# Two-layer hybrid trunk: attention, linear recurrence and gated feed-forward blocks

A Trainium2 kernel in Tile, and a series of changes to it. Each change is traced through the code, then its result is given.

Weights other than `w_gates` stream from HBM through `landing` tiles; the Scalar engine casts each to a float32r `hi`, the Vector engine subtracts to get `lo`, and TensorE accumulates the hi and lo products in PSUM. `half` hands the weights out in the sequence of `order`, while `parts` and `landing` rotate over fixed numbers of slots. In `ffn`, each `unit` computes gate and up columns into eight banks, with a seven-product scheme for the chunks in `seven`, combines the banks in `sums` and the closing sums, applies SiLU, and turns the hidden block through a tile `turned` of tag `one`. Most units defer the moves out of `turned` into `tail`, from which the next unit's `load_seven` calls pop them. Tile supplies semaphores and slots; TensorE keeps program order, while `follow`, `behind` and `ahead` add scheduling edges among casts, rests and sums.

## The inputs

The reference program's inputs, by name, type and shape:

~~~text
x: float32 [1, 256, 2048]
norm_mix: float32 [2, 2048]
norm_ffn: float32 [2, 2048]
attn_w_qkv: float32 [1, 2048, 3072]
attn_q_gain: float32 [1, 128]
attn_k_gain: float32 [1, 128]
attn_w_o: float32 [1, 2048, 2048]
rnn_w_in: float32 [1, 2048, 4096]
rnn_conv_w: float32 [1, 4, 2048]
rnn_conv_b: float32 [1, 2048]
rnn_w_a: float32 [1, 2, 8, 256, 256]
rnn_b_a: float32 [1, 2, 2048]
rnn_w_i: float32 [1, 2, 8, 256, 256]
rnn_b_i: float32 [1, 2, 2048]
rnn_lambda: float32 [1, 2, 2048]
rnn_w_out: float32 [1, 2048, 2048]
ffn_w_gate: float32 [2, 2048, 5632]
ffn_w_up: float32 [2, 2048, 5632]
ffn_w_down: float32 [2, 5632, 2048]
~~~

## The kernel

This version passes the check below.

~~~python
from contextlib import ExitStack
from functools import partial
import numpy as np
import concourse.bacc as bacc
import concourse.bass as bass
import concourse.tile as tile
from concourse import mybir
from concourse._compat import with_exitstack
from concourse.bass_utils import run_bass_kernel_spmd
F32 = mybir.dt.float32
F32R = mybir.dt.float32r
AF = mybir.ActivationFunctionType
ALU = mybir.AluOpType
AX = mybir.AxisListType
P = 128
S = 256
D = 2048
KT = D // P
NQ = 16
NKV = 4
GROUP = NQ // NKV
NBLK = 8
DFF = 5632
PARTS = [8, 8, 8, 8, 12]
UNIT = 4
SEVEN = (0, 1, 2, 4, 5, 6)
FEWER = {0: (0, 5, 6), 1: (4, 5, 6), 2: (1, 4, 5, 6)}
HALF = 8
CHUNK = HALF * P
WIDE = 512
RING = 5
MORE = 2
RAWS = 3
SCRATCH = 8192
NW = D // WIDE
COMMON = {"ssq", "nm", "nr", "rsq_s"}
EPS = 1e-6
LRU_C = 8.0
GRID_W = 64
WARM = 10
FIRST = 41
ONES = 2
NORM = 9
SPREAD = 26
ROTATE = (6, 10, 14, 18)
KEYS = (46, 49, 52, 55)
USUAL = (17, 22, 18, 9, 9)
EARLY = (32, 31, 30, 28, 26, 24)
LATE = ((10, 23, 15, 13, 9), (5, 18, 17, 9, 5))
GATE_BUFS = 4
FRONT = 5
WHEN = (18, 25, 32, 39, 42, 46, 50, 54, 58, 60, 62, 64, 66, 70, 74)
WHEN_FIRST = (37, 40, 44, 48, 51, 54, 58, 61, 63, 65, 67, 69, 71, 75, 79)
WHEN_LAST = (5, 9, 13, 17, 19, 20, 21, 24, 24, 25, 26, 27, 33, 39, 39)
PK = {}
_o = 0
for _n, _w in (
    ("norm_mix", 32), ("gains", 2), ("norm_ffn", 32), ("conv_w", 64), ("conv_b", 16),
    ("b_a", 32), ("b_i", 32), ("lam", 32),
):
    PK[_n] = _o
    _o += _w
PKW = _o
PK0 = 34
AXES = [64 * a + 32 * h + f for h in range(2) for a in range(2) for f in range(32)]
@with_exitstack
def trunk(ctx, tc, w, out):
    nc = tc.nc
    act, dve, pool, pe, sync = nc.scalar, nc.vector, nc.gpsimd, nc.tensor, nc.sync
    cst = ctx.enter_context(tc.tile_pool(name="cst", bufs=1))
    wp = ctx.enter_context(tc.tile_pool(name="wp", bufs=3))
    xp = ctx.enter_context(tc.tile_pool(name="xp", bufs=16))
    tp = ctx.enter_context(tc.tile_pool(name="tp", bufs=2))
    scope = [tp]
    ps_a = ctx.enter_context(tc.tile_pool(name="ps_a", bufs=4, space=bass.MemoryType.PSUM))
    ps_m = ctx.enter_context(tc.tile_pool(name="ps_m", bufs=4, space=bass.MemoryType.PSUM))
    uid = [0]
    def nm(s):
        uid[0] += 1
        return f"{s}_{uid[0]}"
    def tmp(tag, shape=(P, S), dt=F32, bufs=2):
        pl = tp if tag in COMMON else scope[-1]
        return pl.tile(list(shape), dt, tag=tag, name=nm(tag), bufs=bufs)
    newest = {}
    def follow(i, j):
        tc.add_manual_dep(
            i.ins, j.ins.name,
            mybir.DependencyInfo(mybir.DependencyClass.NoSync, mybir.DependencyReason.DATA),
            reason="order",
        )
    ring, held, ft, ahead, tail, parted = [0], [], [], [], [], []
    def parts(shape):
        n = ring[0] = (ring[0] + 1) % (RING + MORE)
        if ft and n >= RING:
            return [scope[-1].tile(shape, F32R, tag="x" + t, name=nm(t), bufs=MORE) for t in ("hi", "lo")]
        return [wp.tile(shape, F32R, tag=t, name=nm(t), bufs=RING) for t in ("hi", "lo")]
    used = [0]
    def landing(shape):
        n = used[0] = (used[0] + 1) % (RING + RAWS)
        if ft and n >= RING:
            return scope[-1].tile(shape, F32, tag="xraw", name=nm("raw"), bufs=RAWS)
        return wp.tile(shape, F32, tag="raw", name=nm("raw"), bufs=RING)
    def behind(key, i):
        if key in newest:
            follow(i, newest[key])
        newest[key] = i
        for rule in [rule for rule in ahead if key == rule[2]]:
            rule[0] -= 1
            if rule[0] == 0:
                follow(i, rule[1])
                ahead.remove(rule)
    def load_half(src, pieces=1, then=None, transfers=1):
        raw = landing([P, CHUNK])
        hi, lo = parts([P, CHUNK])
        n = src.shape[1]
        for i in range(0, n, n // transfers):
            to = raw.rearrange("p (a b) -> p a b", a=n)[:, i : i + n // transfers, :]
            newest["load"] = sync.dma_start(out=to, in_=src[:, i : i + n // transfers, :])
        for i in range(pieces):
            sl = slice(i * CHUNK // pieces, (i + 1) * CHUNK // pieces)
            if i == pieces - 1 and then:
                then()
            behind("cast", act.copy(hi[:, sl], raw[:, sl]))
            behind("rest", dve.tensor_tensor(lo[:, sl], raw[:, sl], hi[:, sl].bitcast(F32), ALU.subtract))
        for rule in held:
            rule[0] -= 1
            if rule[0] < 0:
                follow(newest[rule[1]], rule[2])
        return hi, lo
    def load_seven(srcs, soon):
        raw = [landing([P, 2, WIDE]) for _ in range(2)]
        for r, src in zip(raw, srcs):
            sync.dma_start(out=r, in_=src)
        (b11, b21), (t1, b22) = ([r[:, j, :] for j in range(2)] for r in raw)
        got = {}
        def two(src, names):
            hi, lo = parts([P, 2, WIDE])
            behind("cast", act.copy(hi, src))
            behind("rest", dve.tensor_tensor(lo, src, hi[:].bitcast(F32), ALU.subtract))
            for j, name in enumerate(names):
                got[name] = hi[:, j, :], lo[:, j, :]
        def combine(o, x, y, op, hi, lo):
            behind("rest", dve.tensor_tensor(o, x, y, op))
            behind("cast", act.copy(hi, o))
            return lambda: behind("rest", dve.tensor_tensor(lo, o, hi.bitcast(F32), ALU.subtract))
        if soon:
            behind("rest", dve.tensor_tensor(t1, b11, t1, ALU.add))
        else:
            pool.dma_start(out=t1, in_=b11, accum_op=ALU.add)
        two(raw[0], ("b11", "b21"))
        two(raw[1], ("t1", "b22"))
        if tail:
            tail.pop(0)()
        one = [tmp(t, (P, WIDE), F32R) for t in ("ohi", "olo")]
        hi, lo = parts([P, 2, WIDE])
        got["t2"] = tuple(one)
        got["t3"], got["t4"] = ((hi[:, j, :], lo[:, j, :]) for j in range(2))
        t2 = b22
        rests = [
            combine(t2, t1, b22, ALU.add, *got["t2"]),
            combine(b11, t2, b11, ALU.subtract, *got["t3"]),
            combine(b21, t2, b21, ALU.add, *got["t4"]),
        ]
        while parted:
            follow(parted.pop(), newest["cast"])
        for rest in rests:
            rest()
        return got
    def halves(src):
        return [src[:, a : a + HALF, :] for a in range(0, KT, HALF)]
    def pairs(src):
        return [src[c] for c in range(src.shape[0])]
    def out_order(src, late=1):
        groups = [pairs(src[g]) for g in range(NW)]
        return sum([g[:-late] for g in groups[:2]] + [g[-late:] for g in groups[:2]] + groups[2:], [])
    def ffn_plan():
        at = np.cumsum([0] + PARTS) // UNIT
        plan = [("unit", i) for i in range(at[1])]
        for p in range(len(PARTS) - 1):
            for n, i in enumerate(range(at[p + 1], at[p + 2])):
                plan.append(("unit", i))
                plan += [("down", (p, g)) for g in range(2 * n, min(2 * n + 2, NW))]
        return plan
    def ffn_order(l):
        seq = []
        for what, i in ffn_plan():
            if what == "down":
                seq += pairs(w[f"w_down{l}_{i[0]}"][i[1]])
                continue
            both = [(w[f"w_gate{l}"][i, c], w[f"w_up{l}"][i, c]) for c in range(KT // 2)]
            seq += sum(([b] if c in (FEWER.get(i, SEVEN)) else list(b) for c, b in enumerate(both)), [])
        return seq + out_order(w[f"w_down{l}_{len(PARTS) - 1}"], UNIT // 2)
    order = [w["w_k"][i] for i in range(2 * KT // 4)]
    order += pairs(w["w_v"][0]) + sum((halves(w["w_q"][h]) for h in range(NQ)), [])
    order += out_order(w["w_o"]) + ffn_order(0)
    for b in range(-1, NBLK):
        xin = range(2 * b + 2, 2 * b + 4) if b + 1 < NBLK else []
        yin = range(KT + 2 * b, KT + 2 * b + 2) if b >= 0 else []
        both = [halves(w["w_in"][c]) for c in (*xin, *yin)]
        order += sum(zip(*both), ()) if b < 0 else sum(both, [])
    order += out_order(w["w_out"]) + ffn_order(1)
    taken = [0]
    def half():
        n = taken[0]
        taken[0] += 1
        if n == 0:
            return load_half(order[n], 2, first_x, 2)
        if n < KT // 2 and n % 2 == 0:
            load_x(2 * n, 4)
        if n == KT // 2 - 2:
            load_tables()
        got = load_seven(order[n], all(isinstance(o, bass.AP) for o in order[n - 3 : n])) if isinstance(order[n], tuple) else load_half(order[n], 2 if n == 1 else 1)
        g = n - KT // 2 - 1
        if 0 <= g < NW:
            sl = slice(g * WIDE, (g + 1) * WIDE)
            follow(sync.dma_start(out=x_tm[:, :, sl], in_=w["xt"][:, :, sl]), newest["load"])
        g -= 1
        if 0 < g <= NW:
            follow(newest["cast"], newest["square"])
        if 0 <= g < NW:
            token_squares(g)
        return got
    def narrow():
        hi, lo = half()
        return [(hi[:, i * P : (i + 1) * P], lo[:, i * P : (i + 1) * P]) for i in range(HALF)]
    clock = [0]
    waiting = []
    def later(delay, fn):
        waiting.append((clock[0] + delay, fn))
    def step():
        clock[0] += 1
        due = [i for i, (t, _) in enumerate(waiting) if t <= clock[0]]
        if due:
            waiting.pop(due[0])[1]()
    def flush():
        while waiting:
            waiting.pop(0)[1]()
    def new_acc():
        return ps_a.tile([P, 2 * S], F32, tag="acc", name=nm("acc"))
    TURNED = ((0, 0), (0, 1), (1, 1), (1, 0))
    def blocks(acc, wt, xs, k0, total=KT):
        for i in range(0, len(wt), 2):
            last = k0 + i + 2 == total
            for n, (j, part) in enumerate(TURNED):
                k, w, stop = k0 + i + j, wt[i + j][part], last and n == 3
                if part:
                    pe.matmul(acc[:, S:], w, xs[k][:, :S], start=False, stop=stop)
                else:
                    pe.matmul(acc, w, xs[k], start=(k == 0), stop=stop)
                if n % 2:
                    step()
    def project(xs):
        acc = new_acc()
        for k0 in range(0, len(xs), HALF):
            blocks(acc, narrow(), xs, k0, len(xs))
        return acc
    def three(o, hi, lo, x, start, stop):
        pe.matmul(o, hi, x[:, :S], start=start, stop=False)
        pe.matmul(o, hi, x[:, S:], start=False, stop=False)
        pe.matmul(o, lo, x[:, :S], start=False, stop=stop)
    def project_both(xs):
        banks = [new_acc() for _ in range(2)]
        for k0 in range(0, KT, HALF):
            wts = [narrow() for _ in banks]
            for i in range(0, HALF, HALF // 2):
                for bank, wt in zip(banks, wts):
                    blocks(bank, wt[i : i + HALF // 2], xs, k0 + i)
        return banks
    def block(xs, k, a):
        return tuple(xs[k][:, s + a * P : s + (a + 1) * P] for s in (0, S))
    def product(o, x, wt, start, stop):
        (xh, xl), (wh, wl) = x, wt
        pe.matmul(o, xh, wh, start=start, stop=False)
        pe.matmul(o, xl, wh, start=False, stop=False)
        step()
        pe.matmul(o, xh, wl, start=False, stop=stop)
        step()
    def wide(accs, xs, k0, total, fresh=None):
        hi, lo = half()
        fresh = fresh or (k0 == 0, k0 == 0)
        for n in range(4):
            j, a = (n % 2, n // 2) if k0 + 2 == total else (n // 2, n % 2)
            part = [t[:, j * WIDE : (j + 1) * WIDE] for t in (hi, lo)]
            product(accs[a], block(xs, k0 + j, a), part, j == 0 and fresh[a], k0 + j == total - 1)
    def wide_project(xs, total, bank=new_acc):
        accs = [bank() for _ in range(2)]
        for k0 in range(0, total, 2):
            wide(accs, xs, k0, total)
        return accs
    def add_residual(g, accs, norm, store=False, scale=None):
        for a in range(2):
            o = x_tm[:, a, g * WIDE : (g + 1) * WIDE]
            if scale is None:
                dve.tensor_tensor(o, o, accs[a], ALU.add)
            else:
                dve.scalar_tensor_tensor(o, accs[a], scale[:, a : a + 1], o, ALU.mult, ALU.add)
            if store:
                sync.dma_start(out=out[:, a, g * WIDE : (g + 1) * WIDE], in_=o)
        if norm is not None:
            norm.add(g)
    def groups(xs, total, ready, between, done):
        front = [[new_acc() for _ in range(2)] for _ in range(2)]
        for accs in front:
            for k0 in range(0, ready, 2):
                wide(accs, xs, k0, total)
        between()
        for g in range(NW):
            for k0 in range(ready, total, 2) if g < 2 else ():
                wide(front[g], xs, k0, total)
            done(g, front[g] if g < 2 else wide_project(xs, total))
    def output(xs, norm, close):
        def between():
            flush()
            close()
        groups(xs, KT, KT - 2, between, partial(add_residual, norm=norm))
    def evac(acc, tag):
        t = tmp(tag, bufs=4)
        act.copy(t, acc[:, S:])
        dve.tensor_tensor(t, acc[:, :S], t, ALU.add)
        return t
    def split(dst, src, eng=dve):
        (eng.copy if eng is act else eng.tensor_copy)(dst[:, :S], src)
        newest["split"] = dve.tensor_tensor(dst[:, S:], src, dst[:, :S].bitcast(F32), ALU.subtract)
    x_tm = cst.tile([P, 2, D], F32, tag="x", name="x")
    ident = cst.tile([P, P], F32, tag="ident", name="ident")
    pk = cst.tile([P, PKW], F32, tag="pk", name="pk")
    at = ctx.enter_context(ExitStack())
    ap = at.enter_context(tc.tile_pool(name="ap", bufs=2))
    scope.append(ap)
    xq = [ap.tile([P, 4, S], F32, tag=f"xq{k}", name=f"xq{k}", bufs=1) for k in range(KT // 4)]
    cn = ap.tile([P, 2 * S], F32, tag="cn", name="cn", bufs=1)
    ones = cst.tile([P, P], F32, tag="ones", name="ones")
    act.dma_start(out=pk[:, :PK0], in_=w["pk"][:, :PK0])
    pool.memset(ones, 1.0)
    idle = ps_m.tile([P, P], F32, tag="pm", name=nm("pm"))
    for i in range(WARM):
        pe.matmul(idle, ones, ones, start=True, stop=True)
    rope_c, rope_s = cn[:, :S], cn[:, S:]
    def col(name, i):
        o = PK[name] + i
        return pk[:, o : o + 1]
    def turn_blocks(src, engines, own=None, spread=None):
        turned = tmp("one", (P, 2, WIDE), bufs=1)
        own = tmp("two", (P, 2, WIDE), bufs=1) if own is None else own
        dve.transpose(turned, src)
        t = own.rearrange("p a (b c) -> p (a b) c", c=S)
        def move(i):
            of = turned[32 * i : 32 * i + 32].rearrange("p a (k j c) -> p k a j c", k=4, j=4)
            for j in range(4):
                to = t[32 * j : 32 * j + 32].rearrange("p k (a i c) -> p k a i c", a=2, i=4)
                eng = engines[(4 * i + j) % len(engines)]
                m = (eng.copy if eng is act else eng.tensor_copy)(to[:, :, :, i, :], of[:, :, :, j, :])
                if spread is not None:
                    behind("cast", m)
        for i in range(4):
            move(i) if spread is None else spread.append(partial(move, i))
        return t
    class Norm:
        def __init__(self, gname, gofs):
            self.g = (gname, gofs)
            self.xs = []
            self.ss = tmp("ssq", (P, 2, NW))
            self.forms = {}
        def scale(self, src):
            k = len(self.xs)
            g = col(self.g[0], self.g[1] + k)
            t = xp.tile([P, 2 * S], F32R, tag="xg", name=nm("xg"), bufs=16)
            newest["xh"] = act.activation(t[:, :S], src, AF.Copy, scale=g)
            newest["xl"] = dve.scalar_tensor_tensor(
                t[:, S:], src, g, t[:, :S].bitcast(F32), ALU.mult, ALU.subtract
            )
            self.xs.append(t)
        def square(self, g, a):
            sq = tmp("nsq" if not ft else "form", (P, WIDE), bufs=1 if not ft else 2)
            o = x_tm[:, a, g * WIDE : (g + 1) * WIDE]
            return act.activation(sq, o, AF.Square, accum_out=self.ss[:, a, g : g + 1])
        def add(self, g):
            for a in range(2):
                self.square(g, a)
            if g == NW - 1:
                self.finish()
            self.turn(g, (act, pool) if g < NW - 1 else (dve, act, dve, pool))
            if g == NW - 1 and self.g[0] == "norm_mix":
                held.extend([[4, "cast", newest["xh"]], [4, "rest", newest["xl"]]])
        def turn(self, g, engines):
            t = turn_blocks(x_tm[:, :, g * WIDE : (g + 1) * WIDE], engines)
            for k in range(4):
                self.scale(t[:, k, :])
            for i in range(2):
                if self.g[0] == "norm_ffn" and 2 * g + i in SEVEN:
                    self.form(2 * g + i, t[:, 2 * i : 2 * i + 2, :])
        def form(self, c, src):
            v, t = (tmp("form", (P, 2 * S)).rearrange("p (a b) -> p a b", a=n) for n in (2, 4))
            for j in range(2):
                act.activation(v[:, j, :], src[:, j, :], AF.Copy, scale=col(self.g[0], self.g[1] + 2 * c + j))
            (a11, a21), (a12, a22) = ([v[:, j, a * P : (a + 1) * P] for a in range(2)] for j in range(2))
            for i, x, y, op in (
                (0, a21, a22, ALU.subtract), (1, a11, a21, ALU.subtract),
                (2, t[:, 0, :], a11, ALU.subtract), (3, a12, t[:, 2, :], ALU.add),
            ):
                pool.tensor_tensor(t[:, i, :], x, y, op)
            hi, lo = (tmp(f"f{n}", (P, 4, P), F32R, bufs=len(SEVEN)) for n in "hl")
            act.copy(hi, t)
            dve.tensor_tensor(lo, t, hi[:].bitcast(F32), ALU.subtract)
            self.forms[c] = [(hi[:, i, :], lo[:, i, :]) for i in range(4)]
        def mean(self):
            ms = tmp("nm", (P, 2))
            dve.tensor_reduce(ms, self.ss, AX.X, ALU.add)
            return ms
        def finish(self):
            ms = self.mean()
            dve.tensor_scalar(ms, ms, 1.0 / D, EPS, ALU.mult, ALU.add)
            self.r = rsqrt(ms, "nr")
        def spread(self):
            dg, pst = tmp("dg", bufs=1), ps_m.tile([P, 2 * S], F32, tag="pm", name=nm("pm"))
            for a in range(2):
                sl = slice(a * P, a * P + P)
                dve.tensor_scalar(dg[:, sl], ident, self.r[:, a : a + 1], None, ALU.mult)
                pe.matmul(pst[:, sl], ones, dg[:, sl], start=True, stop=True)
            self.row = tmp("row", bufs=1)
            act.copy(self.row, pst[:, :S])
    def rsqrt(v, tag):
        shape = v.shape
        r = tmp(tag, shape)
        t = tmp("rsq_t" if shape[1] == S else "rsq_s", shape)
        table_act(t, v, AF.Ln)
        table_act(r, t, AF.Exp, scale=-0.5)
        dve.tensor_tensor(t, v, r, ALU.mult)
        dve.scalar_tensor_tensor(t, t, -0.5, r, ALU.mult, ALU.mult)
        dve.scalar_tensor_tensor(r, t, 1.5, r, ALU.add, ALU.mult)
        return r
    prev = [None]
    def table_op(i):
        if prev[0] is not None:
            follow(i, prev[0])
        prev[0] = i
    def table_act(*a, **k):
        table_op(act.activation(*a, **k))
    def ln_exp_tables():
        table_op(act.preload_act_table_set("natural_log_exp_and_others"))
    sync.dma_start(out=xq[0][:, :2, :], in_=w["x"][:, :2, :])
    ln_exp_tables()
    n0 = Norm("norm_mix", 0)
    def load_x(k0, n):
        a = k0 % 4
        sync.dma_start(out=xq[k0 // 4][:, a : a + n, :], in_=w["x"][:, k0 : k0 + n, :])
        for k in range(k0, k0 + n):
            n0.scale(xq[k // 4][:, k % 4, :])
    def first_x():
        for k in range(2):
            n0.scale(xq[0][:, k, :])
        follow(newest["xh"], newest["cast"])
        load_x(2, 2)
    eb = ap.tile([P, S], F32, tag="eb", name="eb", bufs=1)
    ebt = ap.tile([P, 2], F32, tag="ebt", name="ebt", bufs=1)
    gq = ap.tile([P, 1], F32, tag="gq", name="gq", bufs=1)
    rope = []
    r_t = []
    def token_squares(g):
        for a in range(2):
            newest["square"] = n0.square(g, a)
            follow(newest["square"], newest["cast"])
    def load_tables():
        sync.dma_start(out=cn, in_=w["cn"][:, : 2 * S])
        sync.dma_start(out=ident, in_=w["cn"][:, 2 * S :])
        dve.tensor_scalar(gq, col("gains", 0), float(P) ** -0.5, None, ALU.mult)
        tabs = [ap.tile([P, S], F32, tag=f"rope{k}", name=f"rope{k}", bufs=1) for k in range(2)]
        for t, src in zip(tabs, (rope_c, rope_s)):
            act.activation(t, src, AF.Copy, scale=gq)
        for src in (rope_c, rope_s):
            act.activation(src, src, AF.Copy, scale=col("gains", 1))
        rope.extend([tabs, (rope_c, rope_s)])
    def first_rms():
        ms = n0.mean()
        dve.tensor_scalar(ebt, ms, EPS / D, EPS * EPS, ALU.mult, ALU.add)
        dg = eb
        for a in range(2):
            dve.tensor_scalar(dg[:, a * P : (a + 1) * P], ident, ebt[:, a : a + 1], None, ALU.mult)
        dve.tensor_scalar(ms, ms, 1.0 / D, EPS, ALU.mult, ALU.add)
        r_t.append(rsqrt(ms, "rt0"))
        keys_values()
        def over_tokens():
            pst = ps_m.tile([P, 2 * S], F32, tag="pm", name=nm("pm"))
            for a in range(2):
                sl = slice(a * P, a * P + P)
                pe.matmul(pst[:, sl], ones, dg[:, sl], start=True, stop=True)
            act.copy(eb, pst[:, :S])
        later(ONES, over_tokens)
    k_acc = [new_acc() for _ in range(NKV)]
    for i in range(2 * KT // 4):
        wt = narrow()
        for k in (0, 2):
            for j in range(2):
                blocks(k_acc[2 * (i % 2) + j], wt[4 * j + k : 4 * j + k + 2], n0.xs, 4 * (i // 2) + k)
    later(FIRST, first_rms)
    def rope_sum(y, tabs, dst, eng=pool):
        c, s = tabs
        b = tmp("hb")
        for i in range(2):
            j = 1 - i
            eng.tensor_tensor(b[64 * j : 64 * j + 64], y[64 * i : 64 * i + 64], s[64 * i : 64 * i + 64], ALU.mult)
        eng.tensor_tensor(dst, y, c, ALU.mult)
        eng.tensor_tensor(dst, dst, b, ALU.add)
    def key(h, acc):
        y = evac(acc, "hy")
        sq = tmp("hsq" if h < 2 else "hq")
        pair = tmp("pr", (P, 2, S)) if h % 2 == 0 else None
        kf.extend([pair[:, i, :] for i in range(2)] if pair is not None else [])
        def rotate():
            act.activation(sq, y, AF.Square)
            rope_sum(y, rope[1], kf[h], dve)
        def stage():
            pst = ps_m.tile([P, 2 * S], F32, tag="pm", name=nm("pm"))
            pe.matmul(pst[:, :S], ones, sq, start=True, stop=True)
            v = tmp("fg")
            dve.scalar_tensor_tensor(v, pst[:, :S], 1.0 / P, eb, ALU.mult, ALU.add)
            dve.tensor_tensor(kf[h], kf[h], rsqrt(v, "fu"), ALU.mult)
            split(kT[h], kf[h])
        later(ROTATE[h], rotate)
        later(KEYS[h], stage)
    kf = []
    kT, vt, v_all = [], [], []
    def keys_values():
        kv = [ap.tile([P, 2, 2 * S], F32R, tag=f"xq{k}", name=f"kv{k}", bufs=1) for k in range(KT // 4)]
        kT.extend(kv[h // 2][:, h % 2, :] for h in range(NKV))
        v_all.extend(t.rearrange("p h (a b d) -> p a b h d", a=2, b=2) for t in kv[2:])
        vt.extend(v_all[h // 2][:, :, :, h % 2, :] for h in range(NKV))
    for h in range(NKV):
        key(h, k_acc[h])
    for a, acc in enumerate(wide_project(n0.xs, KT)):
        r = r_t[0][:, a : a + 1]
        for src, v in zip(acc.rearrange("p (t h d) -> t p h d", t=2, h=2), v_all):
            act.activation(v[:, 0, a], src, AF.Copy, scale=r)
            dve.scalar_tensor_tensor(v[:, 1, a], src, r, v[:, 0, a].bitcast(F32), ALU.mult, ALU.subtract)
    sync.dma_start(out=pk[:, PK0:], in_=w["pk"][:, PK0:])
    def attend(h, acc, dst):
        late = h >= NQ - 1
        eng = dve if late else pool
        d_sum, d_sc, d_turn, d_val, d_split = LATE[h - NQ] if h >= NQ - 2 else USUAL
        if h < len(EARLY):
            d_sc = EARLY[h]
        g = h // GROUP
        y = evac(acc, "hy")
        q = tmp("hq")
        rope_sum(y, rope[0], q, eng)
        qs = tmp("qs", (P, 2 * S), F32R)
        ms = tmp("ms", (P, 2))
        factor = []
        def sums():
            yt = ps_m.tile([P, 2, P], F32, tag="pm", name=nm("pm"))
            for a in range(2):
                pe.transpose(yt[:, a, :], y[:, a * P : (a + 1) * P], ident)
            for a in range(2):
                act.activation(yt[:, a, :], yt[:, a, :], AF.Square, accum_out=ms[:, a : a + 1])
            v = tmp("hv2", (P, 2))
            dve.scalar_tensor_tensor(v, ms, 1.0 / P, ebt, ALU.mult, ALU.add)
            factor.append(rsqrt(v, "hf2"))
        def scores():
            sc = ps_m.tile([P, 2, S], F32, tag="pm", name=nm("pm"))
            for a in range(2):
                three(sc[:, a, :], qs[:, a * P : (a + 1) * P], qs[:, S + a * P : S + (a + 1) * P], kT[g], True, True)
            f = factor.pop()
            mx = tmp("mx", (P, 2))
            dve.tensor_reduce(mx, sc, AX.X, ALU.max, negate=True)
            ahead.append([4, dve.tensor_tensor(mx, mx, f, ALU.mult), "rest"])
            pr = tmp("pr", (P, 2, S))
            sm = tmp("sm", (P, 2))
            for a in range(2):
                o = slice(a, a + 1)
                table_act(pr[:, a, :], sc[:, a, :], AF.Exp, bias=mx[:, o], scale=f[:, o], accum_out=sm[:, o])
            rs = tmp("rs", (P, 2))
            ahead.append([5, dve.reciprocal(rs, sm), "rest"])
            for a in range(2):
                divided = act.activation(pr[:, a, :], pr[:, a, :], AF.Copy, scale=rs[:, a : a + 1])
            ahead.append([5, divided, "cast"])
            def turn():
                pt = ps_m.tile([P, 2, S], F32, tag="pm", name=nm("pm"))
                for b in range(2):
                    for a in range(2):
                        pe.transpose(pt[:, b, a * P : (a + 1) * P], pr[:, a, b * P : (b + 1) * P], ident)
                pT = tmp("pT", (P, 2, 2 * S), F32R)
                ahead.append([4, act.copy(pT[:, :, :S], pt), "cast"])
                rest = dve.tensor_tensor(pT[:, :, S:], pt, pT[:, :, :S].bitcast(F32), ALU.subtract)
                ahead.append([4, rest, "rest"])
                def values():
                    po = ps_m.tile([P, 2 * S], F32, tag="pm", name=nm("pm"))
                    for b in range(2):
                        three(po[:, :S], vt[g][:, 0, b, :], vt[g][:, 1, b, :], pT[:, b, :], b == 0, b == 1)
                    split(dst, po[:, :S], act)
                later(d_val, values)
            later(d_turn, turn)
        later(d_split, partial(split, qs, q))
        later(d_sum, sums)
        later(d_sc, scores)
    def act_four():
        return xp.tile([P, UNIT, 2 * S], F32R, tag="act", name=nm("act"), bufs=4)
    def act_tiles(n):
        return [t[:, i, :] for t in [act_four() for _ in range(n // UNIT)] for i in range(UNIT)]
    o_t = act_tiles(NQ)
    for h in range(NQ):
        attend(h, project(n0.xs), o_t[h])
    cs = cst.tile([P, 32], F32, tag="cs", name="cs")
    ncs = cst.tile([P, 32], F32, tag="ncs", name="ncs")
    def decay_constants():
        lam = pk[:, PK["lam"] : PK["lam"] + 32]
        e, s, s2, q = (tmp(f"lr{i}", (P, 32), bufs=1) for i in range(4))
        dve.tensor_scalar(s, lam, -1.0, None, ALU.mult)
        dve.tensor_tensor(e, lam, s, ALU.max)
        table_act(e, e, AF.Exp, scale=-1.0)
        dve.tensor_scalar(s2, e, 2.0, None, ALU.add)
        dve.reciprocal(s2, s2)
        dve.tensor_tensor(e, e, s2, ALU.mult)
        dve.tensor_tensor(s2, e, e, ALU.mult)
        dve.tensor_scalar(q, s2, 2.0 / 15.0, 2.0 / 13.0, ALU.mult, ALU.add)
        for d in (11, 9, 7, 5, 3, 1):
            dve.tensor_tensor(q, q, s2, ALU.mult)
            dve.tensor_scalar(q, q, 2.0 / d, None, ALU.add)
        dve.tensor_tensor(q, q, e, ALU.mult)
        dve.scalar_tensor_tensor(q, s, 0.0, q, ALU.max, ALU.add)
        dve.tensor_scalar(cs, q, LRU_C, None, ALU.mult)
        dve.tensor_scalar(ncs, q, -LRU_C, None, ALU.mult)
    def begin_ffn():
        scope.pop()
        ft.append(ExitStack())
        scope.append(ft[0].enter_context(tc.tile_pool(name="fp", bufs=2)))
    def end_attention():
        decay_constants()
        at.close()
        begin_ffn()
    nf = Norm("norm_ffn", 0)
    output(o_t, nf, end_attention)
    def ffn(norm, nxt):
        def bank():
            return ps_m.tile([P, 2 * S], F32, tag="pm", name=nm("pm"))
        def unit(seven, beside, engines, soon):
            xs, r = norm.xs, [norm.r[:, a : a + 1] for a in range(2)]
            m1, p5, p6, p7 = (bank() for _ in range(4))
            c11, c21, c12, c22 = (new_acc() for _ in range(4))
            new = [m1, p5, p7, p6, c11, c21, c12, c22]
            def fresh(o):
                n = len(new)
                new[:] = [b for b in new if b is not o]
                return len(new) < n
            one, h = (tmp(n, (P, 2, WIDE), bufs=1) for n in ("one", "two"))
            (base, u), (v, x) = ([t[:, a, :] for a in range(2)] for t in (one, h))
            def sums():
                follow(act.copy(base, m1), newest["cast"])
                dve.tensor_tensor(u, base, p6, ALU.add)
                dve.tensor_tensor(v, u, p5, ALU.subtract)
                dve.tensor_tensor(u, u, p7, ALU.add)
                ahead.append([2, dve.tensor_tensor(x, u, p5, ALU.subtract), "rest"])
            for c in range(KT // 2):
                if c not in seven:
                    for pair in ((c11, c21), (c12, c22)):
                        wide(pair, xs, 2 * c, KT, [fresh(o) for o in pair])
                        if pair[0] is c11 and c == seven[-1] + 1:
                            sums()
                    continue
                wt, end = half(), c == seven[-1]
                n1, n3, n2, n4 = norm.forms[c]
                a11, a12, a22 = block(xs, 2 * c, 0), block(xs, 2 * c + 1, 0), block(xs, 2 * c + 1, 1)
                for o, y, b in (
                    (m1, a11, "b11"), (c11, a12, "b21"), (p5, n1, "t1"), (c12, n4, "b22"),
                    (p6, n2, "t2"), (p7, n3, "t3"), (c21, a22, "t4"),
                ):
                    product(o, y, wt[b], fresh(o), end and any(o is m for m in (m1, p5, p7, p6)))
            for o, y, b in ((base, base, c11), (u, u, c21)):
                features = dve.tensor_tensor(o, y, b, ALU.add)
            for a, (o, y, b) in enumerate(((base, v, c12), (u, x, c22))):
                table_act(o, o, AF.Silu, scale=r[a])
                last = dve.tensor_tensor(y, b, y, ALU.subtract)
            dve.tensor_tensor(h, h, one, ALU.mult)
            ahead.extend([[1 if soon else 3, features, "rest"], [2 if soon else 4, last, "rest"]])
            t, ht = act_four(), turn_blocks(h, engines, h, tail if beside else None)
            def whole(move=list):
                move()
                act.copy(t[:, :, :S], ht)
                dve.tensor_tensor(t[:, :, S:], ht, t[:, :, :S].bitcast(F32), ALU.subtract)
            if beside:
                tail.append(partial(whole, tail.pop()))
            else:
                whole()
            return [t[:, k, :] for k in range(UNIT)]
        hid = [[] for _ in PARTS]
        ends = np.cumsum(PARTS) // UNIT
        for what, i in ffn_plan():
            if what == "unit":
                hid[int(np.searchsorted(ends, i, "right"))] += unit(FEWER.get(i, SEVEN), 0 < i < ends[-1] - 1, (act,) if i < ends[-1] - 1 else (act, dve), i < ends[0])
            else:
                for a, acc in enumerate(wide_project(hid[i[0]], PARTS[i[0]], bank)):
                    t = tmp("form", (P, WIDE))
                    m = act.activation(t, acc, AF.Copy, scale=norm.r[:, a : a + 1])
                    if i[1] % 2:
                        parted.append(m)
                    pool.dma_start(out=x_tm[:, a, i[1] * WIDE : (i[1] + 1) * WIDE], in_=t, accum_op=ALU.add)
        if nxt is not None:
            ln_exp_tables()
        groups(hid[-1], PARTS[-1], PARTS[-1] - UNIT, lambda: None, partial(add_residual, norm=nxt, store=nxt is None, scale=norm.r))
        scope.pop()
        ft.pop().close()
    nr = Norm("norm_mix", KT)
    ffn(nf, nr)
    rt = ctx.enter_context(ExitStack())
    scope.append(rt.enter_context(tc.tile_pool(name="rp", bufs=2)))
    later(SPREAD, nr.spread)
    def conv_branch(ct, bank, first=False):
        t, run = evac(bank, "ev"), bank[:, S:]
        b = tmp("cb", (P, S + 4))
        pool.memset(b[:, 0:2], 0.0)
        pool.memset(b[:, S + 2 : S + 4], 0.0)
        dve.tensor_tensor(b[:, 2 : S + 2], t, nr.row, ALU.mult)
        xc = tmp("xc", bufs=4)
        tap = act.activation(run, b[:, 0:S], AF.Identity, bias=col("conv_b", ct), scale=col("conv_w", ct))
        for k in range(1, 4):
            o = xc if k == 3 else run
            dve.scalar_tensor_tensor(o, b[:, k : k + S], col("conv_w", KT * k + ct), run, ALU.mult, ALU.add)
        xs = tmp("xs", (P, 2 * S), F32R, bufs=4)
        split(xs, xc)
        if first:
            ahead.extend([[FRONT, tap, "cast"], [FRONT, newest["split"], "rest"]])
        return xc, xs
    def gelu_branch(ct):
        bank = project(nr.xs)
        y = tmp("gl") if ct >= KT - 2 else bank[:, S:]
        dve.tensor_tensor(y, evac(bank, "ev"), nr.row, ALU.mult)
        return y
    gate_w = {}
    def load_gates(n, queue=sync):
        if n >= 4 * NBLK:
            return
        b, g = divmod(n, 4)
        lo = tmp("glo", (P, 4, P), F32R, bufs=GATE_BUFS)
        hi = tmp("ghi", (P, 4, P), F32R, bufs=GATE_BUFS)
        raw = tmp("graw", (P, 4, P), bufs=GATE_BUFS)
        queue.dma_start(out=raw, in_=w["w_gates"][b, :, 4 * g : 4 * g + 4, :])
        pool.tensor_copy(hi, raw)
        pool.tensor_tensor(lo, raw, hi[:].bitcast(F32), ALU.subtract)
        gate_w[n] = hi, lo
    class Block:
        def __init__(self, b):
            self.b = b
            self.eng = pool if b < NBLK - 1 else dve
            self.xcs, self.ys = [], []
            self.gate, self.th, self.hs = {}, {}, {}
        def gelu(self):
            for y in self.ys:
                table_act(y, y, AF.Gelu_apprx_tanh)
        def gates(self, g):
            b = self.b
            hi, lo = gate_w.pop(4 * b + g)
            pst = ps_m.tile([P, 2 * S], F32, tag="pm", name=nm("pm"))
            for j in range(2):
                o = pst[:, j * S : (j + 1) * S]
                for k in range(2):
                    m = 2 * k + j
                    x = self.xcs[k][1]
                    three(o, hi[:, m, :], lo[:, m, :], x, k == 0, k == 1)
            load_gates(4 * b + g + GATE_BUFS)
            for j in range(2):
                bias = col("b_a" if g < 2 else "b_i", (g % 2) * KT + 2 * b + j)
                sg = tmp(f"sg{g}")
                table_act(sg, pst[:, j * S : (j + 1) * S], AF.Sigmoid, bias=bias)
                if g >= 2:
                    pool.tensor_tensor(sg, sg, self.xcs[j][0], ALU.mult)
                else:
                    self.th[g, j] = pst[:, j * S : (j + 1) * S]
                    c = g * KT + 2 * b + j
                    table_act(self.th[g, j], sg, AF.Tanh, scale=cs[:, c : c + 1])
                self.gate[g, j] = sg
        def decay(self, d, j):
            a, th, c = self.gate[d, j], self.th[d, j], d * KT + 2 * self.b + j
            table_act(a, a, AF.Exp, scale=ncs[:, c : c + 1])
            q = tmp("sq", bufs=4)
            act.activation(q, a, AF.Square)
            dve.scalar_tensor_tensor(th, q, 1.0, th, ALU.add, ALU.mult)
        def scan(self, d, j):
            a, th = self.gate[d, j], self.th[d, j]
            table_act(th, th, AF.Sqrt)
            dve.tensor_tensor(th, th, self.gate[2 + d, j], ALU.mult)
            h = tmp("h", bufs=4)
            if d == 0:
                dve.tensor_tensor_scan(h, a, th, 0.0, ALU.mult, ALU.add)
            else:
                dve.tensor_tensor_scan(h[:, ::-1], a[:, ::-1], th[:, ::-1], 0.0, ALU.mult, ALU.add)
                self.eng.tensor_tensor(self.hs[j], self.hs[j], h, ALU.add)
            self.hs.setdefault(j, h)
        def finish(self, j):
            y = self.ys[j]
            dve.tensor_tensor(y, self.hs[j], y, ALU.mult)
            split(g_t[2 * self.b + j], y)
    g_t = act_tiles(KT)
    units = [(d, j) for j in range(2) for d in range(2)]
    blk = nxt = None
    for b in range(-1, NBLK):
        blk, nxt = nxt, Block(b + 1) if b + 1 < NBLK else None
        if b > 0:
            held.clear()
        if blk:
            work = [partial(blk.gates, g) for g in range(4)]
            work += [partial(blk.decay, *u) for u in units]
            work += [partial(blk.scan, *u) for u in units]
            work += [blk.gelu] + [partial(blk.finish, j) for j in range(2)]
            when = WHEN_LAST if not nxt else WHEN if b else WHEN_FIRST
            for t, fn in zip(when, work):
                later(t, fn)
        if nxt:
            banks = [] if blk else project_both(nr.xs)
            nxt.xcs = [conv_branch(2 * b + 2 + i, banks[i] if banks else project(nr.xs), not blk) for i in range(2)]
            if not blk:
                for g in range(GATE_BUFS):
                    load_gates(g, pool)
        if blk:
            blk.ys = [gelu_branch(2 * b + i) for i in range(2)]
    def end_recurrence():
        ln_exp_tables()
        rt.close()
        begin_ffn()
    nf = Norm("norm_ffn", KT)
    output(g_t, nf, end_recurrence)
    ffn(nf, None)
def _tiles(a):
    k, n = a.shape
    return np.ascontiguousarray(a.reshape(k // P, P, n // P, P).transpose(2, 1, 0, 3))
def _wide(a):
    k, n = a.shape
    return np.ascontiguousarray(a.reshape(k // (2 * P), 2, P, n // WIDE, WIDE).transpose(3, 0, 2, 1, 4))
def _feat(a):
    return a.reshape(-1, P).T
def _consts():
    f = np.float32
    nf = P // 4
    freqs = f(10000.0) ** (-np.arange(nf, dtype=f) / f(nf))
    p = np.array(AXES)
    t = np.arange(S)
    axis, half, fr = p // 64, (p % 64) // 32, freqs[p % 32]
    pos = np.where(axis[:, None] == 0, (t // GRID_W)[None, :], (t % GRID_W)[None, :]).astype(f)
    ang = pos * fr[:, None]
    sgn = np.where(half == 0, f(1.0), f(-1.0))[:, None]
    eye = np.eye(P, dtype=f)
    return np.ascontiguousarray(np.concatenate([np.cos(ang), np.sin(ang) * sgn, eye], 1).astype(f))
def kernel(**inp):
    inp = {k: np.asarray(v) for k, v in inp.items()}
    pk = np.concatenate(
        [
            _feat(inp["norm_mix"]), np.stack([inp["attn_q_gain"][0], inp["attn_k_gain"][0]], 1)[AXES],
            _feat(inp["norm_ffn"]), _feat(inp["rnn_conv_w"][0]),
            _feat(inp["rnn_conv_b"][0]), _feat(inp["rnn_b_a"][0]), _feat(inp["rnn_b_i"][0]),
            _feat(inp["rnn_lambda"][0]),
        ],
        1,
    )
    w_qkv = inp["attn_w_qkv"][0]
    heads = np.arange((NQ + NKV) * P).reshape(-1, P)[:, AXES].reshape(-1)
    w_qk, w_v = w_qkv[:, heads], w_qkv[:, (NQ + NKV) * P :]
    w_k = w_qk[:, NQ * P :].reshape(4, 4, P, 2, 2, P).transpose(0, 3, 2, 4, 1, 5)
    w_k = np.ascontiguousarray(w_k).reshape(8, P, HALF, P)
    arr = {
        "x": np.ascontiguousarray(inp["x"][0].reshape(S, KT, P).transpose(2, 1, 0)),
        "xt": np.ascontiguousarray(inp["x"][0].reshape(2, P, D).transpose(1, 0, 2)),
        "pk": np.ascontiguousarray(pk),
        "cn": _consts(),
        "w_q": _tiles(w_qk[:, : NQ * P]),
        "w_v": _wide(w_v),
        "w_k": w_k,
        "w_o": _wide(inp["attn_w_o"][0]),
        "w_in": _tiles(inp["rnn_w_in"][0]),
        "w_out": _wide(inp["rnn_w_out"][0]),
    }
    gates = np.concatenate([inp["rnn_w_a"][0], inp["rnn_w_i"][0]], 0)
    gates = gates.reshape(4, NBLK, 2, P, 2, P).transpose(1, 3, 0, 2, 4, 5)
    arr["w_gates"] = np.ascontiguousarray(gates).reshape(NBLK, P, 16, P)
    for l in range(2):
        for m in ("gate", "up"):
            arr[f"w_{m}{l}"] = _wide(inp[f"ffn_w_{m}"][l])
        r0 = 0
        for p, n in enumerate(PARTS):
            arr[f"w_down{l}_{p}"] = _wide(inp["ffn_w_down"][l][r0 * P : (r0 + n) * P])
            r0 += n
    nc = bacc.Bacc("TRN2", target_bir_lowering=False, num_devices=1, dynamic_dma_scratch_size=SCRATCH)
    w = {n: nc.dram_tensor(f"in_{n}_dram", a.shape, F32, kind="ExternalInput").ap() for n, a in arr.items()}
    out = nc.dram_tensor("out_0_dram", (P, 2, D), F32, kind="ExternalOutput").ap()
    with tile.TileContext(nc, schedule_with_timeline_sim=True) as tc:
        with tc.manual_schedule(engines={mybir.EngineType.PE}):
            trunk(tc, w, out)
    r = run_bass_kernel_spmd(nc, [{f"in_{n}_dram": a for n, a in arr.items()}], core_ids=[0])
    got = np.asarray(r.results[0]["out_0_dram"])
    return np.ascontiguousarray(got.transpose(1, 0, 2)).reshape(1, S, D)
~~~

## The check

Each version is built for the chip and then run in the instruction-level simulator with its race detector on. The run must end, and the outputs must be finite and agree with the reference within bounds. A version can fail by a data race (a PSUM bank conflict among them), a semaphore race, a deadlock, NaN or inf, wrong values, a read of memory that it has not written, or a refusal by the build. The simulator fills memory that was never written with NaN and refuses most reads of bytes that still belong to an earlier tile. Tile gives a tile its slot at its first write; tiles of one tag take their slots in the order in which the code first writes them, while other ready work may be reordered; a deadlock over slots is found when the kernel is built.

## Change 1, to the kernel above

~~~diff
--- before.py
+++ after.py
@@ -199,8 +199,10 @@
         both = [halves(w["w_in"][c]) for c in (*xin, *yin)]
         order += sum(zip(*both), ()) if b < 0 else sum(both, [])
     order += out_order(w["w_out"]) + ffn_order(1)
-    taken = [0]
+    taken, stock = [0], []
     def half():
+        return stock.pop(0) if stock else bring()
+    def bring():
         n = taken[0]
         taken[0] += 1
         if n == 0:
@@ -632,7 +634,7 @@
     def ffn(norm, nxt):
         def bank():
             return ps_m.tile([P, 2 * S], F32, tag="pm", name=nm("pm"))
-        def unit(seven, beside, engines, soon):
+        def unit(seven, beside, engines, soon, early):
             xs, r = norm.xs, [norm.r[:, a : a + 1] for a in range(2)]
             m1, p5, p6, p7 = (bank() for _ in range(4))
             c11, c21, c12, c22 = (new_acc() for _ in range(4))
@@ -645,7 +647,9 @@
             (base, u), (v, x) = ([t[:, a, :] for a in range(2)] for t in (one, h))
             def sums():
                 follow(act.copy(base, m1), newest["cast"])
-                dve.tensor_tensor(u, base, p6, ALU.add)
+                first = dve.tensor_tensor(u, base, p6, ALU.add)
+                if early:
+                    follow(first, newest["rest"])
                 dve.tensor_tensor(v, u, p5, ALU.subtract)
                 dve.tensor_tensor(u, u, p7, ALU.add)
                 ahead.append([2, dve.tensor_tensor(x, u, p5, ALU.subtract), "rest"])
@@ -672,21 +676,24 @@
             dve.tensor_tensor(h, h, one, ALU.mult)
             ahead.extend([[1 if soon else 3, features, "rest"], [2 if soon else 4, last, "rest"]])
             t, ht = act_four(), turn_blocks(h, engines, h, tail if beside else None)
-            def whole(move=list):
-                move()
+            def whole():
                 act.copy(t[:, :, :S], ht)
                 dve.tensor_tensor(t[:, :, S:], ht, t[:, :, :S].bitcast(F32), ALU.subtract)
             if beside:
-                tail.append(partial(whole, tail.pop()))
+                wholes.append(whole)
+                tail.append(whole)
             else:
                 whole()
             return [t[:, k, :] for k in range(UNIT)]
+        wholes = []
         hid = [[] for _ in PARTS]
         ends = np.cumsum(PARTS) // UNIT
         for what, i in ffn_plan():
             if what == "unit":
-                hid[int(np.searchsorted(ends, i, "right"))] += unit(FEWER.get(i, SEVEN), 0 < i < ends[-1] - 1, (act,) if i < ends[-1] - 1 else (act, dve), i < ends[0])
+                hid[int(np.searchsorted(ends, i, "right"))] += unit(FEWER.get(i, SEVEN), i < ends[-1] - 1, (act,) if i < ends[-1] - 1 else (act, dve), i == 0, 0 < i < ends[0])
             else:
+                while any(t in wholes[: ends[i[0]]] for t in tail):
+                    tail.pop(0)()
                 for a, acc in enumerate(wide_project(hid[i[0]], PARTS[i[0]], bank)):
                     t = tmp("form", (P, WIDE))
                     m = act.activation(t, acc, AF.Copy, scale=norm.r[:, a : a + 1])
~~~

The change defers the first unit's moves too, makes `whole` its own `tail` entry, splits `half` into `stock` and `bring`, and adds an edge before one sum. Two things are to be checked: whether each move popped in `load_seven` can run before the next unit needs the slot of tag `one`, and whether the `while` loop traces every needed `whole` before `wide_project` reads its `act` tiles.

Unit 0 leaves five entries in `tail`: four moves, then `whole`. `FEWER[1]` is (4, 5, 6), so unit 1's three `load_seven` calls pop three moves before `sums()` at c = 7. The fourth move still reads unit 0's `turned`, and tag `one` has one slot, so `act.copy(base, m1)` waits for that move.

The move is popped in unit 2's `load_seven` at c = 1, where `behind("cast", m)` places it after the cast of `raw[1]`, which reads `t1`. The three preceding `order` entries are plain APs, so `t1` comes from a Vector add on the `rest` chain. The rule for `x` counts 2: c = 7's second rest, then unit 2's first c = 0 rest, which must follow `x`. The chain puts the `t1` add later still. `x` needs `u`, `u` needs `base`, `base` needs the slot, the slot needs the move: the circle is closed.

After unit 2's four pops, the `while` loop traces two moves and unit 1's `whole` before `wide_project`, so that place holds.

Verdict: it deadlocks.

Result: the version deadlocked.

~~~text
DeadlockException: Deadlock detected!
Tile one_752_3566 (needed by I-3883, InstTensorCopy from kernel.py::649) is waiting for a slot of tag 'one' of pool 'fp' (bufs=1); all of that tag's slots are held by one_743_3556.
Tile raw_874_4185 (needed by I-4187, InstDMACopy from kernel.py::133) is waiting for a slot of tag 'xraw' of pool 'fp' (bufs=3); all of that tag's slots are held by raw_842_4013, raw_845_4031, raw_848_4049.
Tile raw_854_4085 (needed by I-4087, InstDMACopy from kernel.py::133) is waiting for a slot of tag 'raw' of pool 'wp' (bufs=5); all of that tag's slots are held by raw_826_3926, raw_829_3944, raw_832_3962, raw_833_3963, raw_851_4067.
[cut]
~~~

## Change 2, to the kernel above

~~~diff
--- before.py
+++ after.py
@@ -199,8 +199,10 @@
         both = [halves(w["w_in"][c]) for c in (*xin, *yin)]
         order += sum(zip(*both), ()) if b < 0 else sum(both, [])
     order += out_order(w["w_out"]) + ffn_order(1)
-    taken = [0]
+    taken, stock = [0], []
     def half():
+        return stock.pop(0) if stock else bring()
+    def bring():
         n = taken[0]
         taken[0] += 1
         if n == 0:
@@ -632,7 +634,7 @@
     def ffn(norm, nxt):
         def bank():
             return ps_m.tile([P, 2 * S], F32, tag="pm", name=nm("pm"))
-        def unit(seven, beside, engines, soon):
+        def unit(seven, beside, engines, soon, early):
             xs, r = norm.xs, [norm.r[:, a : a + 1] for a in range(2)]
             m1, p5, p6, p7 = (bank() for _ in range(4))
             c11, c21, c12, c22 = (new_acc() for _ in range(4))
@@ -645,7 +647,9 @@
             (base, u), (v, x) = ([t[:, a, :] for a in range(2)] for t in (one, h))
             def sums():
                 follow(act.copy(base, m1), newest["cast"])
-                dve.tensor_tensor(u, base, p6, ALU.add)
+                first = dve.tensor_tensor(u, base, p6, ALU.add)
+                if early:
+                    follow(first, newest["rest"])
                 dve.tensor_tensor(v, u, p5, ALU.subtract)
                 dve.tensor_tensor(u, u, p7, ALU.add)
                 ahead.append([2, dve.tensor_tensor(x, u, p5, ALU.subtract), "rest"])
@@ -653,7 +657,10 @@
                 if c not in seven:
                     for pair in ((c11, c21), (c12, c22)):
                         wide(pair, xs, 2 * c, KT, [fresh(o) for o in pair])
+                        if tail and pair[0] is c11 and (c > seven[-1] or tail[0] in wholes):
+                            tail.pop(0)()
                         if pair[0] is c11 and c == seven[-1] + 1:
+                            stock.extend([bring() for _ in range(3 if early else 0)])
                             sums()
                     continue
                 wt, end = half(), c == seven[-1]
@@ -672,21 +679,24 @@
             dve.tensor_tensor(h, h, one, ALU.mult)
             ahead.extend([[1 if soon else 3, features, "rest"], [2 if soon else 4, last, "rest"]])
             t, ht = act_four(), turn_blocks(h, engines, h, tail if beside else None)
-            def whole(move=list):
-                move()
+            def whole():
                 act.copy(t[:, :, :S], ht)
                 dve.tensor_tensor(t[:, :, S:], ht, t[:, :, :S].bitcast(F32), ALU.subtract)
             if beside:
-                tail.append(partial(whole, tail.pop()))
+                wholes.append(whole)
+                tail.append(whole)
             else:
                 whole()
             return [t[:, k, :] for k in range(UNIT)]
+        wholes = []
         hid = [[] for _ in PARTS]
         ends = np.cumsum(PARTS) // UNIT
         for what, i in ffn_plan():
             if what == "unit":
-                hid[int(np.searchsorted(ends, i, "right"))] += unit(FEWER.get(i, SEVEN), 0 < i < ends[-1] - 1, (act,) if i < ends[-1] - 1 else (act, dve), i < ends[0])
+                hid[int(np.searchsorted(ends, i, "right"))] += unit(FEWER.get(i, SEVEN), i < ends[-1] - 1, (act,) if i < ends[-1] - 1 else (act, dve), i == 0, 0 < i < ends[0])
             else:
+                while any(t in wholes[: ends[i[0]]] for t in tail):
+                    tail.pop(0)()
                 for a, acc in enumerate(wide_project(hid[i[0]], PARTS[i[0]], bank)):
                     t = tmp("form", (P, WIDE))
                     m = act.activation(t, acc, AF.Copy, scale=norm.r[:, a : a + 1])
~~~

The change defers the first unit's moves, makes `whole` its own `tail` entry, pops `tail` beside `wide` too, and brings three loads early into `stock`. Two things are to be checked: whether `stock` returns weights in the order `wide` consumes them and within the ring's slots, and whether every deferred move and `whole` can finish before the next unit needs the slots of `one` and `two`.

`stock` is filled only in unit 1, at c = 7, with c = 7's second half and unit 2's two c = 0 halves, since `FEWER[2]` starts at 1. All three are `load_half` pairs and `half` pops from the front, so each `wide` gets its own weights. `parts` rotates over 5 + 2 slots. Counting back seven from the third load passes two stocked loads, c = 7's first and three parts of c = 6, ending at c = 5's last part. Its matmuls precede c = 7 and use nothing from `sums`, so the slot comes free.

Unit 1 pops three moves in `load_seven` and the fourth beside `wide` at c = 7, before `base` is written, so every reader of `turned` precedes it. Unit 0's `whole` is popped at unit 2's c = 0 and holds the slot of `two` that `v` needs, but carries no `follow`; it needs only the moves and a free `act` tile. Unit 2 pops four moves, then `whole` at c = 7. Later units have six `load_seven` calls for five entries.

Verdict: it passes the check.

Result: the version passed the check.

## Change 3, on top of change 2

~~~diff
--- before.py
+++ after.py
@@ -645,14 +645,18 @@
                 return len(new) < n
             one, h = (tmp(n, (P, 2, WIDE), bufs=1) for n in ("one", "two"))
             (base, u), (v, x) = ([t[:, a, :] for a in range(2)] for t in (one, h))
+            def link(i):
+                if early:
+                    follow(i, chain[-1])
+                    chain.append(i)
+                return i
             def sums():
+                chain.append(newest["rest"])
                 follow(act.copy(base, m1), newest["cast"])
-                first = dve.tensor_tensor(u, base, p6, ALU.add)
-                if early:
-                    follow(first, newest["rest"])
-                dve.tensor_tensor(v, u, p5, ALU.subtract)
-                dve.tensor_tensor(u, u, p7, ALU.add)
-                ahead.append([2, dve.tensor_tensor(x, u, p5, ALU.subtract), "rest"])
+                link(dve.tensor_tensor(u, base, p6, ALU.add))
+                link(dve.tensor_tensor(v, u, p5, ALU.subtract))
+                link(dve.tensor_tensor(u, u, p7, ALU.add))
+                ahead.append([2, link(dve.tensor_tensor(x, u, p5, ALU.subtract)), "rest"])
             for c in range(KT // 2):
                 if c not in seven:
                     for pair in ((c11, c21), (c12, c22)):
@@ -672,23 +676,26 @@
                 ):
                     product(o, y, wt[b], fresh(o), end and any(o is m for m in (m1, p5, p7, p6)))
             for o, y, b in ((base, base, c11), (u, u, c21)):
-                features = dve.tensor_tensor(o, y, b, ALU.add)
+                features = link(dve.tensor_tensor(o, y, b, ALU.add))
             for a, (o, y, b) in enumerate(((base, v, c12), (u, x, c22))):
                 table_act(o, o, AF.Silu, scale=r[a])
-                last = dve.tensor_tensor(y, b, y, ALU.subtract)
+                newest["end"] = last = link(dve.tensor_tensor(y, b, y, ALU.subtract))
             dve.tensor_tensor(h, h, one, ALU.mult)
-            ahead.extend([[1 if soon else 3, features, "rest"], [2 if soon else 4, last, "rest"]])
+            counts = (1, 2) if soon else (2, 2) if early else (3, 4)
+            ahead.extend([n, i, "rest"] for n, i in zip(counts, (features, last)))
             t, ht = act_four(), turn_blocks(h, engines, h, tail if beside else None)
             def whole():
                 act.copy(t[:, :, :S], ht)
-                dve.tensor_tensor(t[:, :, S:], ht, t[:, :, :S].bitcast(F32), ALU.subtract)
+                lo = dve.tensor_tensor(t[:, :, S:], ht, t[:, :, :S].bitcast(F32), ALU.subtract)
+                if beside:
+                    follow(lo, newest["end"])
             if beside:
                 wholes.append(whole)
                 tail.append(whole)
             else:
                 whole()
             return [t[:, k, :] for k in range(UNIT)]
-        wholes = []
+        wholes, chain = [], []
         hid = [[] for _ in PARTS]
         ends = np.cumsum(PARTS) // UNIT
         for what, i in ffn_plan():
~~~

The change chains one unit's vector sums with `link`, retunes its `ahead` counts, and makes a deferred `whole`'s subtraction follow `newest["end"]`. Two things are to be checked: whether the `newest["end"]` that `lo` follows can complete before `lo` releases its tile of tag `two`, and whether the `chain` edges together with the `ahead` rules on `rest` form no cycle.

Unit 1 pops unit 0's four moves: three in `load_seven` at c = 4, 5, 6 and one beside `wide` at c = 7. Unit 0's `whole` is then at the front, and `tail[0] in wholes` pops it at unit 2's c = 0. By that time unit 1 has set `newest["end"]` to its second `dve.tensor_tensor(y, b, y, ALU.subtract)`, which reads unit 1's `x`.

`lo` reads `ht`, unit 0's tile of tag `two`, which has `bufs=1`, so the slot is released only after `lo`. Unit 1's `link(dve.tensor_tensor(v, u, p5, ALU.subtract))` is the first write of the next tile of that tag. `v` waits for the slot, `x` is chained after `v`, the closing subtraction reads `x`, `lo` follows that subtraction, and the slot waits for `lo`. With one slot the circle is closed.

The `chain` starts at a rest traced before it, the third stocked load's. The rules with count 2 bind only the second rest of unit 2's c = 1. No cycle arises there.

Verdict: it deadlocks.

Result: the version deadlocked.

~~~text
DeadlockException: Deadlock detected!
Tile raw_874_4193 (needed by I-4195, InstDMACopy from kernel.py::133) is waiting for a slot of tag 'xraw' of pool 'fp' (bufs=3); all of that tag's slots are held by raw_842_4019, raw_845_4037, raw_848_4055.
Tile raw_864_4142 (needed by I-4144, InstDMACopy from kernel.py::133) is waiting for a slot of tag 'raw' of pool 'wp' (bufs=5); all of that tag's slots are held by raw_832_3968, raw_833_3969, raw_851_4073, raw_854_4091, raw_855_4092.
Tile two_753_3567 (needed by I-3907, InstTensorTensor from kernel.py::657) is waiting for a slot of tag 'two' of pool 'fp' (bufs=1); all of that tag's slots are held by two_681_3221.
[cut]
~~~

## Change 4, on top of change 2

~~~diff
--- before.py
+++ after.py
@@ -647,9 +647,7 @@
             (base, u), (v, x) = ([t[:, a, :] for a in range(2)] for t in (one, h))
             def sums():
                 follow(act.copy(base, m1), newest["cast"])
-                first = dve.tensor_tensor(u, base, p6, ALU.add)
-                if early:
-                    follow(first, newest["rest"])
+                dve.tensor_tensor(u, base, p6, ALU.add)
                 dve.tensor_tensor(v, u, p5, ALU.subtract)
                 dve.tensor_tensor(u, u, p7, ALU.add)
                 ahead.append([2, dve.tensor_tensor(x, u, p5, ALU.subtract), "rest"])
~~~

The change removes the edge that placed the early unit's first sum into `u` behind `newest["rest"]`. Two things are to be checked: whether the data dependencies on `base`, `u` and `p6` alone keep that sum and its readers in order, and whether the three loads in `stock` and the `ahead` rules on `rest` can all proceed wherever that sum is scheduled.

`act.copy(base, m1)` writes `base`; the first sum reads `base` and `p6` and writes `u`. `v` reads `u` before `p7` is added into it, and `x` reads the new `u`. These are reads after writes and writes after reads on tracked tiles, so Tile orders them. The last product into `p6` is issued at c = 6, before `sums()`. The removed edge tied the sum to a rest whose `raw`, `hi` and `lo` the sum never touches, so the order of values stays.

The three stocked casts and rests are traced before `sums()`; the third reuses the slot of c = 5's last part, whose matmuls need no sum. The casts come before `base`, and the rests can proceed on either side of the sum. The next rests belong to unit 2's c = 1: number 2 follows `x`, number 3 `features`, number 4 `last`. `base` gets its slot because the fourth move is popped at c = 7 behind an earlier cast. `v` gets `two` from unit 0's `whole`, which follows no rest. Hence `x` can run before rest number 2.

Verdict: it passes the check.

Result: the version passed the check.

## Change 5, on top of change 4

~~~diff
--- before.py
+++ after.py
@@ -199,10 +199,8 @@
         both = [halves(w["w_in"][c]) for c in (*xin, *yin)]
         order += sum(zip(*both), ()) if b < 0 else sum(both, [])
     order += out_order(w["w_out"]) + ffn_order(1)
-    taken, stock = [0], []
+    taken = [0]
     def half():
-        return stock.pop(0) if stock else bring()
-    def bring():
         n = taken[0]
         taken[0] += 1
         if n == 0:
@@ -645,20 +643,23 @@
                 return len(new) < n
             one, h = (tmp(n, (P, 2, WIDE), bufs=1) for n in ("one", "two"))
             (base, u), (v, x) = ([t[:, a, :] for a in range(2)] for t in (one, h))
+            def link(i):
+                if early:
+                    follow(i, chain[-1])
+                    chain.append(i)
+                return i
             def sums():
+                chain.append(newest["rest"])
                 follow(act.copy(base, m1), newest["cast"])
-                dve.tensor_tensor(u, base, p6, ALU.add)
-                dve.tensor_tensor(v, u, p5, ALU.subtract)
-                dve.tensor_tensor(u, u, p7, ALU.add)
-                ahead.append([2, dve.tensor_tensor(x, u, p5, ALU.subtract), "rest"])
+                link(dve.tensor_tensor(u, base, p6, ALU.add))
+                link(dve.tensor_tensor(v, u, p5, ALU.subtract))
+                link(dve.tensor_tensor(u, u, p7, ALU.add))
+                ahead.append([2, link(dve.tensor_tensor(x, u, p5, ALU.subtract)), "rest"])
             for c in range(KT // 2):
                 if c not in seven:
                     for pair in ((c11, c21), (c12, c22)):
                         wide(pair, xs, 2 * c, KT, [fresh(o) for o in pair])
-                        if tail and pair[0] is c11 and (c > seven[-1] or tail[0] in wholes):
-                            tail.pop(0)()
                         if pair[0] is c11 and c == seven[-1] + 1:
-                            stock.extend([bring() for _ in range(3 if early else 0)])
                             sums()
                     continue
                 wt, end = half(), c == seven[-1]
@@ -670,23 +671,26 @@
                 ):
                     product(o, y, wt[b], fresh(o), end and any(o is m for m in (m1, p5, p7, p6)))
             for o, y, b in ((base, base, c11), (u, u, c21)):
-                features = dve.tensor_tensor(o, y, b, ALU.add)
+                features = link(dve.tensor_tensor(o, y, b, ALU.add))
             for a, (o, y, b) in enumerate(((base, v, c12), (u, x, c22))):
                 table_act(o, o, AF.Silu, scale=r[a])
-                last = dve.tensor_tensor(y, b, y, ALU.subtract)
+                newest["end"] = last = link(dve.tensor_tensor(y, b, y, ALU.subtract))
             dve.tensor_tensor(h, h, one, ALU.mult)
-            ahead.extend([[1 if soon else 3, features, "rest"], [2 if soon else 4, last, "rest"]])
+            counts = (1, 2) if soon else (2, 2) if early else (3, 4)
+            ahead.extend([n, i, "rest"] for n, i in zip(counts, (features, last)))
             t, ht = act_four(), turn_blocks(h, engines, h, tail if beside else None)
             def whole():
                 act.copy(t[:, :, :S], ht)
-                dve.tensor_tensor(t[:, :, S:], ht, t[:, :, :S].bitcast(F32), ALU.subtract)
+                lo = dve.tensor_tensor(t[:, :, S:], ht, t[:, :, :S].bitcast(F32), ALU.subtract)
+                if beside:
+                    follow(lo, newest["end"])
             if beside:
                 wholes.append(whole)
                 tail.append(whole)
             else:
                 whole()
             return [t[:, k, :] for k in range(UNIT)]
-        wholes = []
+        wholes, chain = [], []
         hid = [[] for _ in PARTS]
         ends = np.cumsum(PARTS) // UNIT
         for what, i in ffn_plan():
~~~

The change removes `stock` and the pops beside `wide`, chains one unit's vector sums with `link`, and makes a deferred `whole`'s subtraction follow `newest["end"]`. Two things are to be checked: whether moves left in `tail` after `sums` can run before the new tile of tag `one` is written, and whether `newest["end"]` never depends on the slot of tag `two` that `lo` still reads.

Unit 0 puts four moves and `whole` into `tail`. Unit 1 has `load_seven` only at c = 4, 5, 6, so three moves are popped and the fourth is left when `sums()` traces `act.copy(base, m1)`. That move reads unit 0's `turned`, which holds the one slot of `one`. It is popped in unit 2's `load_seven` at c = 1, behind the cast of `raw[1]`.

That cast reads `t1`, written by a Vector add on the `rest` chain because three plain APs precede it in `order`. The chain is held by `ahead`: unit 2's first c = 0 rest follows `x`, and its second follows `features` and `last`. All three need `base`, `base` needs the slot, the slot needs the move, and the move needs that cast. The circle is closed.

The second place fails too. Unit 0's `whole` is popped at unit 2's c = 4, so `lo` follows unit 1's `newest["end"]`, which needs `v`, which needs the slot of `two` that `lo` keeps. `base` stops first, since `v` reads `u`, computed from `base`.

Verdict: it deadlocks.

Result: the version deadlocked.

~~~text
DeadlockException: Deadlock detected!
Tile one_752_3566 (needed by I-3883, InstTensorCopy from kernel.py::653) is waiting for a slot of tag 'one' of pool 'fp' (bufs=1); all of that tag's slots are held by one_743_3556.
Tile raw_874_4185 (needed by I-4187, InstDMACopy from kernel.py::133) is waiting for a slot of tag 'xraw' of pool 'fp' (bufs=3); all of that tag's slots are held by raw_842_4013, raw_845_4031, raw_848_4049.
Tile raw_854_4085 (needed by I-4087, InstDMACopy from kernel.py::133) is waiting for a slot of tag 'raw' of pool 'wp' (bufs=5); all of that tag's slots are held by raw_826_3926, raw_829_3944, raw_832_3962, raw_833_3963, raw_851_4067.
[cut]
~~~
